# A change to a kernel

A Trainium2 kernel in raw Bass. Each change is traced through the code before it is run; then its result is given, and at the end why.

## The inputs

From the reference program:

~~~python
D_MODEL = 1024
BATCH = 1
SEQ = 512
DEPTH = 2
HEAD_DIM = 64
BLOCK = 128
EPS = 1e-6
NEG = -1e30
A_HEADS = 4
A_QK_DIM = 2 * HEAD_DIM
A_V_DIM = 2 * HEAD_DIM
B_HEADS = 8
B_KV_HEADS = 2
B_HALF_WINDOW = 128
C_PATTERNS = ((128, 1), (512, 4), (2048, 16))
C_HEADS_PER_GROUP = 4
C_HEADS = C_HEADS_PER_GROUP * len(C_PATTERNS)
D_HEADS = 12
D_Q_LORA = 384
D_KV_LORA = 256
D_NOPE = 64
D_ROPE = 32
D_V = 64
ROPE_THETA = 10000.0
NUM_BUCKETS = 32
MAX_DISTANCE = 1024
N_BIAS_HEADS = A_HEADS + B_HEADS
D_FF = -(-8 * D_MODEL // (3 * 256)) * 256
AB_IN = A_HEADS * (2 * A_QK_DIM + A_V_DIM) + (B_HEADS + 2 * B_KV_HEADS) * HEAD_DIM
AB_OUT = A_HEADS * A_V_DIM + B_HEADS * HEAD_DIM
CD_IN = 3 * C_HEADS * HEAD_DIM + D_Q_LORA + D_KV_LORA + D_ROPE
CD_OUT = C_HEADS_PER_GROUP * HEAD_DIM + D_HEADS * D_V
kernel_name = 'hybrid_diff_swa_dilated_mla_encoder'
_drawn_inputs = setup_inputs
def setup_inputs(seed: int = 0) -> dict:
    key = jax.random.key(seed)
    ks = jax.random.split(key, 24)
    f = jnp.float32
    ne = (DEPTH + 1) // 2
    no = DEPTH // 2
    def w(k, shape, fan_in):
        return jax.random.normal(k, shape, f) * fan_in ** -0.5
    def gain(k, shape):
        return 1.0 + 0.05 * jax.random.normal(k, shape, f)
    return {
        'x': jax.random.normal(ks[0], (BATCH, SEQ, D_MODEL), f),
        'bias_table': 0.3 * jax.random.normal(ks[1], (NUM_BUCKETS, N_BIAS_HEADS), f),
        'attn_norm': gain(ks[2], (DEPTH, D_MODEL)),
        'ffn_norm': gain(ks[3], (DEPTH, D_MODEL)),
        'final_norm': gain(ks[4], (D_MODEL,)),
        'ab_w_in': w(ks[5], (ne, D_MODEL, AB_IN), D_MODEL),
        'ab_lambda_q1': 0.1 * jax.random.normal(ks[6], (ne, HEAD_DIM), f),
        'ab_lambda_k1': 0.1 * jax.random.normal(ks[7], (ne, HEAD_DIM), f),
        'ab_lambda_q2': 0.1 * jax.random.normal(ks[8], (ne, HEAD_DIM), f),
        'ab_lambda_k2': 0.1 * jax.random.normal(ks[9], (ne, HEAD_DIM), f),
        'ab_subln': gain(ks[10], (ne, A_V_DIM)),
        'ab_sink': 0.5 * jax.random.normal(ks[11], (ne, B_HEADS), f),
        'ab_w_o': w(ks[12], (ne, AB_OUT, D_MODEL), AB_OUT),
        'cd_w_in': w(ks[13], (no, D_MODEL, CD_IN), D_MODEL),
        'cd_q_norm': gain(ks[14], (no, D_Q_LORA)),
        'cd_w_q_b': w(ks[15], (no, D_Q_LORA, D_HEADS * (D_NOPE + D_ROPE)), D_Q_LORA),
        'cd_kv_norm': gain(ks[16], (no, D_KV_LORA)),
        'cd_w_kv_b': w(ks[17], (no, D_KV_LORA, D_HEADS * (D_NOPE + D_V)), D_KV_LORA),
        'cd_w_o': w(ks[18], (no, CD_OUT, D_MODEL), CD_OUT),
        'ffn_w_gate': w(ks[19], (DEPTH, D_MODEL, D_FF), D_MODEL),
        'ffn_w_up': w(ks[20], (DEPTH, D_MODEL, D_FF), D_MODEL),
        'ffn_w_down': w(ks[21], (DEPTH, D_FF, D_MODEL), D_FF),
    }
def setup_inputs(seed=0):
    import zlib
    import numpy as np
    out = dict(_drawn_inputs(seed))
    spreads = {}
    factors = {'ab_lambda_q1': 3.417,
     'ab_lambda_k2': 8.0,
     'ab_sink': 8.0,
     'cd_q_norm': 8.0,
     'cd_kv_norm': 6.124}
    for name, (base, spread) in spreads.items():
        noise = np.random.default_rng([zlib.crc32(name.encode()), seed]).standard_normal(out[name].shape)
        drawn = base * np.exp(spread * noise) if base else spread * noise
        out[name] = __import__('jax').numpy.asarray(drawn.astype(out[name].dtype))
    for name, factor in factors.items():
        out[name] = (out[name] * factor).astype(out[name].dtype)
    return out
~~~

## The kernel

This version passes the check below. Parts that the changes do not touch are left out, as marked.

~~~python
import math
from contextlib import ExitStack
import numpy as np
import concourse.bass as bass
from concourse import mybir
F32 = mybir.dt.float32
F32R = mybir.dt.float32r
ALU = mybir.AluOpType
ACT = mybir.ActivationFunctionType
AX = mybir.AxisListType
P = 128
T = 512
DM = 1024
KC = DM // P
TB = T // P
D_FF = 2816
FC = D_FF // P
DOWN_HALF = FC // 2
HD = 64
# ... lines 20 to 25 left out
A_HEADS, B_HEADS = 4, 8
D_HEADS, D_NOPE, D_ROPE = 12, 64, 32
QC, KVC = 3, 2
D_TILES = QC + KVC
# ... lines 30 to 38 left out
U_LAT = U_C + N_C
N_LAT = QC + KVC + 2
U_D = U_LAT + N_LAT
# ... lines 42 to 45 left out
VECS = ((1024, 1, 1 << 20, 0, 4), (512, 1, 128, 4, 8), (384, 1, 64, 0, 4), (256, 4, 64, 4, 4), (256, 4, 127, 8, 4))
# ... lines 47 to 53 left out
def build_program(nc, io):
    with ExitStack() as ctx:
# ... lines 56 to 71 left out
        pn = sb("pn", [P, 2, T])
        tq = sb("tq", [P, 2, T + P])
        bias = sb("bias", [P, 2, 1024])
        og = sb("og", [P, 3, T])
# ... lines 76 to 86 left out
        neg_max = sb("neg_max", [P, 32])
# ... lines 88 to 111 left out
        s_bank = [pb("s0"), pb("s1")]
        t_bank = [pb("t0"), pb("t1")]
# ... lines 114 to 143 left out
        s_ready = sem("s_ready")
        scored = sem("scored")
        shift_ready = sem("shift_ready")
        exp_done = sem("exp_done")
        recip_done = sem("recip_done")
        part_done = sem("part_done")
        p_ready = sem("p_ready")
        t_ready = sem("t_ready")
        pt_hi = sem("pt_hi")
        t_free = sem("t_free")
# ... lines 154 to 191 left out
        def load_unit(sp, u, slot, name=None, first=None, j=None):
            if name is None:
                src, first = unit_source(u)
                at = src[u - first]
                static = True
            else:
                src = io[name]
                at = src[bass.ds(j, 1)].rearrange("a p n -> (a p) n")
                static = False
# ... lines 201 to 203 left out
        def prep_hi(act, u, slot, tiles, half=None):
# ... lines 205 to 209 left out
            act.activation(w_hi[:, slot, 0:n], raw[:, slot, 0:n], ACT.Copy).then_inc(w_hi_done, 1)
        def prep_lo(pool, u, slot, tiles):
            pool.wait_ge(w_hi_done, u + 1)
            n = tiles * P
            pool.tensor_tensor(w_lo[:, slot, 0:n], raw[:, slot, 0:n], w_hi[:, slot, 0:n].bitcast(F32),
                               ALU.subtract).then_inc(w_lo_done, 1)
# ... lines 216 to 241 left out
        def act_chunk(act, k, m, par, gain, with_xg=True, first_two=False):
# ... lines 243 to 245 left out
            if with_xg:
                g = gains[:, gain + m:gain + m + 1] if isinstance(m, int) else gains[:, bass.ds(m + gain, 1)]
                x_m, hi_m = chunk(xT, m), xg_chunk(0, m)
                act.activation(hi_m, x_m, ACT.Copy, scale=g).then_inc(xg_hi_done, 1)
# ... lines 250 to 254 left out
        def chunk(t, m):
            return t[:, m, :] if isinstance(m, int) else t[:, bass.ds(m, 1), :].rearrange("p a t -> p (a t)")
        def xg_chunk(part, m):
            return xg[:, part, m, :] if isinstance(m, int) else xg[:, part, bass.ds(m, 1), :].rearrange("p a t -> p (a t)")
        def dve_chunk_lo(dve, k, m, gain):
            dve.wait_ge(xg_hi_done, 8 * k + m + 1)
            g = gains[:, gain + m:gain + m + 1] if isinstance(m, int) else gains[:, bass.ds(m + gain, 1)]
            dve.scalar_tensor_tensor(xg_chunk(1, m), chunk(xT, m), g, xg_chunk(0, m).bitcast(F32),
                                     ALU.mult, ALU.subtract).then_inc(xg_lo_done, 1)
# ... lines 264 to 280 left out
            return (u // 3) % 2 if u < A_UNITS else (0 if u < U_QB else (u - U_QB) % 2)
        def b_keys(b):
            return max(0, b - 1), min(TB, b + 2)
# ... lines 284 to 290 stand in the diff
        def a_set(h, b):
            return 5 * h + b + 1
        def b_set(n):
            return A_SETS + n + 1
        def sync_program(sp):
# ... lines 296 to 304 left out
            def store_rows(v):
                length, _, _, first, heads = VECS[v]
                src = bass.AP(vec_dram.tensor, first * VEC_LEN + VEC_AT[v], [[VEC_LEN, heads], [0, P], [1, length]])
                dst = bass.AP(rep_dram.tensor, REP_AT[v], [[P * length, heads], [length, P], [1, length]])
                sp.dma_start(dst, src).then_inc(rows_stored[v], 16)
            def load_bias(v, head, slot, width, dst=None):
                length, _, _, first, _ = VECS[v]
                src = bass.AP(rep_dram.tensor, REP_AT[v] + (head - first) * P * length + P - 1,
# ... lines 313 to 323 left out
            for h in range(A_HEADS):
# ... lines 325 to 328 left out
                sp.wait_ge(scored, 8 * (h + 1))
# ... lines 330 to 334 left out
            for e in range(B_HEADS):
                for u in {0: (U_QB + 2, U_QB + 3), 2: (U_WO0,), 4: (U_WO0 + 1,)}.get(e, ()):
                    load_unit(sp, u, u % 2)
                if e + 2 < B_HEADS:
                    sp.wait_ge(scored, 8 * A_HEADS + 4 * (e + 1))
# ... lines 340 to 379 left out
        def pool_qk_lo(pool, i, u, dst):
            pool.wait_ge(qk_hi, i + 1)
            pool.tensor_tensor(dst[1], tq[:, u % 2, 0:T], dst[0].bitcast(F32), ALU.subtract).then_inc(qk_lo, 1)
# ... lines 383 to 385 left out
        def pool_evac_ab(pool, u):
            prep_lo(pool, u + 2, u % 2, KC)
            if kind_ab(u) != "v":
                pool_qk_lo(pool, qk_index(u), u, qk_dst(u))
        def pool_oc_lo(pool, c, src, before=0):
            pool.wait_ge(oc_hi, before + c + 1)
            pool.tensor_tensor(oc[:, 1, c, :], src, oc[:, 0, c, :].bitcast(F32), ALU.subtract).then_inc(oc_lo, 1)
        def pool_ab(pool):
# ... lines 394 to 397 left out
            for h in range(A_HEADS):
                for b in range(TB):
# ... lines 400 to 403 left out
                    if h >= 1 and b == 3:
                        pool_oc_lo(pool, h - 1, og[:, 1, :])
            for n in range(B_STEPS):
# ... lines 407 to 409 left out
                    pool_root(pool, A_HEADS)
                if n == 3:
# ... lines 412 to 419 stand in the diff
            pool_acc_start(pool, k)
            with pool.Fori(0, KC // 2) as i:
                for s in range(2):
                    prep_lo(pool, i * 2 + (u0 + s + 2), (u0 + s) % 2, KC)
# ... lines 424 to 427 left out
        def pool_ffn(pool, layer):
# ... lines 429 to 431 left out
            def hidden_lo(f, par):
                pool.wait_ge(h_hi, f + f0 + 1)
                pool.tensor_tensor(hid_chunk(1, f), pn[:, par, :], hid_chunk(0, f).bitcast(F32),
                                   ALU.subtract).then_inc(h_lo, 1)
            with pool.Fori(0, FC // 2 - 1) as i:
                for par in range(2):
                    f = i * 2 + par
                    prep_lo(pool, f * 2 + (u0 + 2), u0 % 2, KC)
                    prep_lo(pool, f * 2 + (u0 + 3), (u0 + 1) % 2, KC)
                    hidden_lo(f, par)
            for par in range(2):
                f = FC - 2 + par
                tiles = KC if par == 0 else DOWN_HALF
                prep_lo(pool, u0 + 2 * f + 2, u0 % 2, tiles)
                prep_lo(pool, u0 + 2 * f + 3, (u0 + 1) % 2, tiles)
# ... lines 447 to 464 left out
        def scalar_program(act):
# ... lines 466 to 468 left out
            act.dma_start(og[0:NB + 1, 0, :], io["one_hot"][:, VEC_AT[3]:VEC_LEN]).then_inc(consts_loaded, 16)
            act.dma_start(gains[:, :], io["gains"]).then_inc(consts_loaded, 16)
            act.dma_start(sink[:, :], bass.AP(io["sink"].tensor, 0, [[0, P], [1, B_HEADS]])).then_inc(consts_loaded, 16)
            act.dma_start(og[:, 1, 0:4 * HD], bass.AP(io["lambdas"].tensor, 0, [[0, P], [1, 4 * HD]])).then_inc(consts_loaded, 16)
# ... lines 473 to 484 left out
        def act_evac_ab(act, u):
            prep_hi(act, u + 2, u % 2, KC)
            if kind_ab(u) != "v":
                act.wait_ge(proj_t, u + 1)
                act.activation(qk_dst(u)[0], tq[:, u % 2, 0:T], ACT.Copy).then_inc(qk_hi, 1)
# ... lines 490 to 492 left out
        def act_set(act, n, dst, src):
            act.wait_ge(t_ready, n + 1)
            act.activation(dst, src, ACT.Copy).then_inc(pt_hi, 1)
        def bank3(bank, blocks, width=P):
            return bank[:, 0:blocks * width].rearrange("p (a t) -> p a t", a=blocks)
        def act_ab(act):
# ... lines 499 to 501 left out
            for h in range(A_HEADS):
                for b in range(TB):
                    n = 4 * h + b
                    for s in (2 * n, 2 * n + 1):
                        act.wait_ge(scored, s + 1)
# ... lines 507 to 509 left out
                    if b == 0:
                        act_set(act, a_set(h, -1), v_ab[:, h % 2, 0, :, :], bank3(t_bank[a_set(h, -1) % 2], TB))
# ... lines 512 to 515 left out
                    act_set(act, a_set(h, b), pt_ab[:, h % 2, 0, :, b * P:(b + 1) * P], bank3(t_bank[a_set(h, b) % 2], TB))
                    if h >= 1 and b == 3:
                        act_oc_a(act, h - 1)
            for n in range(B_STEPS):
# ... lines 520 to 527 stand in the diff
                        act.wait_ge(pv_done, A_HEADS - 1 + m // 4)
                    act_set(act, b_set(m), pt_ab[:, (m // 4) % 2, 0, ks:ke, b * P:(b + 1) * P],
                            bank3(t_bank[b_set(m) % 2], ke - ks))
                if n < B_TILES:
# ... lines 532 to 537 left out
                    act.activation(sc[:, s % 4, 0:w], sc[:, s % 4, 0:w], ACT.Exp, scale=-1.0,
                                   bias=neg_max[:, s % 8:s % 8 + 1], accum_out=row_sum[:, s % 8:s % 8 + 1])
                    act.activation(sink_exp[:, s % 8:s % 8 + 1], neg_max[:, s % 8:s % 8 + 1], ACT.Exp,
# ... lines 541 to 548 stand in the diff
                    act_evac_ab(act, U_QB + 1 + n // 8)
        def act_o_norm(act, h):
            act.wait_ge(pv_done, h + 1)
            if h >= 1:
                act.wait_ge(oc_lo, h)
            act.activation(og[:, 1, :], o_bank[:, :], ACT.Square)
            act.activation(og[:, 0, :], o_bank[:, :], ACT.Copy).then_inc(o_copied, 1)
        def act_oc_a(act, h):
            act.wait_ge(bc_used, 2 + h)
            act.activation(oc[:, 0, h, :], og[:, 1, :], ACT.Copy).then_inc(oc_hi, 1)
        def act_o_b(act, e):
            act.wait_ge(pv_done, A_HEADS + e + 1)
            if e % 2 == 0:
                act.wait_ge(oc_lo, A_HEADS + e // 2)
            half = e % 2
            act.activation(og[half * HD:(half + 1) * HD, 0, :], o_bank[0:HD, :], ACT.Copy).then_inc(o_copied, 1)
            if half:
                act.wait_ge(o_copied, A_HEADS + e + 1)
                act.activation(oc[:, 0, A_HEADS + e // 2, :], og[:, 0, :], ACT.Copy).then_inc(oc_hi, 1)
        def act_wo(act, layer):
# ... lines 569 to 572 left out
            def panel(m, s):
                prep_hi(act, m + (u0 + 2), (u0 + s) % 2, KC, half_of(m, u0 + 2, s))
                act_chunk(act, k, m, s, gain, first_two=isinstance(m, int) and m < 2)
# ... lines 576 to 583 left out
        def act_ffn(act, layer):
# ... lines 585 to 588 left out
            def hidden(f, par, u, tiles, half=None):
# ... lines 590 to 596 left out
                act.activation(hid_chunk(0, f), pn[:, par, :], ACT.Copy).then_inc(h_hi, 1)
# ... lines 598 to 603 left out
            for par in range(2):
                f = FC - 2 + par
                tiles = KC if par == 0 else DOWN_HALF
# ... lines 607 to 618 left out
            for m in (KC - 2, KC - 1):
                tiles = DOWN_HALF if m == KC - 2 else (KC if layer == 0 else 0)
                down(m, m % 2, u1 + 2 * m + 2, tiles)
        def vector_program(dve):
# ... lines 623 to 632 left out
            dve.scalar_tensor_tensor(lam[:, 4:5], lam[:, 3:4], LAMBDA_INIT, lam[:, 2:3], ALU.subtract, ALU.subtract).then_inc(lam_step, 1)
# ... lines 634 to 661 left out
        def dve_set(dve, n, dst_lo, src, dst_hi):
            dve.wait_ge(pt_hi, n + 1)
            dve.tensor_tensor(dst_lo, src, dst_hi.bitcast(F32), ALU.subtract).then_inc(t_free, 1)
        def score(dve, s, width, bank, bias_ap):
            dve.wait_ge(s_ready, s + 1)
            dve.tensor_tensor_reduce(out=sc[:, s % 4, 0:width], in0=bank[:, 0:width], in1=bias_ap, scale=-1.0, scalar=BIG,
                                     op0=ALU.add, op1=ALU.min, accum_out=neg_max[:, s % 8:s % 8 + 1]).then_inc(scored, 1)
        def dve_ab(dve):
            for u in range(3):
                dve_evac_ab(dve, u)
            for h in range(A_HEADS):
                dve.wait_ge(bias_loaded[h % 2], 16 * (h // 2 + 1))
                for b in range(TB):
                    n = 4 * h + b
                    for s in (2 * n, 2 * n + 1):
                        score(dve, s, T, s_bank[s % 2], bias[:, h % 2, 384 - b * P:384 - b * P + T])
# ... lines 678 to 687 left out
                    if b == 0:
                        k = a_set(h, -1)
                        dve_set(dve, k, v_ab[:, h % 2, 1, :, :], bank3(t_bank[k % 2], TB), v_ab[:, h % 2, 0, :, :])
# ... lines 691 to 694 left out
                    if h >= 1 and b == 2:
                        dve_diag(dve, h, og[:, 2, :])
# ... lines 697 to 700 left out
                    dve_set(dve, k, pt_ab[:, h % 2, 1, :, cols], bank3(t_bank[k % 2], TB), pt_ab[:, h % 2, 0, :, cols])
            for n in range(B_STEPS):
                if n == 0:
# ... lines 704 to 711 stand in the diff
                    ks, ke = b_keys(b)
                    w = (ke - ks) * P
                    head = e // 2 + 4 * (e % 2)
                    c = s % 8
                    if b == 0:
                        dve.wait_ge(bias_loaded[e % 2], 16 * ((A_HEADS + e) // 2 + 1))
                    j0 = (ks - b + 1) * P
                    score(dve, s, w, s_bank[s % 2], bias[:, e % 2, j0:j0 + w])
# ... lines 720 to 733 stand in the diff
                    cols = slice(b * P, (b + 1) * P)
                    dve_set(dve, k, pt_ab[:, (m // 4) % 2, 1, ks:ke, cols], bank3(t_bank[k % 2], ke - ks),
                            pt_ab[:, (m // 4) % 2, 0, ks:ke, cols])
                if n in (12, 20):
                    dve_evac_ab(dve, U_QB + 1 + n // 8)
        def dve_norm_b(dve, n):
            s = 8 * A_HEADS + n
            ks, ke = b_keys(n % 4)
            w = (ke - ks) * P
            c = s % 8
            dve.wait_ge(exp_done, s + 1)
            dve.tensor_tensor(row_sum[:, c:c + 1], row_sum[:, c:c + 1], sink_exp[:, c:c + 1], ALU.add).then_inc(part_done, 1)
            dve.wait_ge(part_done, 4 * A_HEADS + n + 1)
            dve.reciprocal(inv_sum[:, c:c + 1], row_sum[:, c:c + 1]).then_inc(recip_done, 1)
            dve.wait_ge(recip_done, 4 * A_HEADS + n + 1)
            dve.tensor_scalar(pn[:, n % 2, 0:w], sc[:, s % 4, 0:w], inv_sum[:, c:c + 1], None, ALU.mult).then_inc(p_ready, 1)
        def dve_o_norm(dve, h):
            dve.wait_ge(bc_ready, 2 + h)
            dve.scalar_tensor_tensor(og[:, 1, :], og[:, 0, :], sub_gain[:, 0:1], m_bank[:, :], ALU.mult,
                                     ALU.mult).then_inc(bc_used, 1)
        def dve_panel(dve, k, m, u_last, bank, gain, with_xg=True):
# ... lines 755 to 772 left out
        def dve_ffn(dve, layer):
# ... lines 774 to 778 left out
            def hidden(f, par, u, first=False):
# ... lines 780 to 814 left out
        def unit_step(pe, u, kc, tiles, bank, rhs, slot, free=None, chunks=None):
# ... lines 816 to 830 left out
        def pe_set(pe, n, src, blocks, identity=None):
            if n >= 2:
                pe.wait_ge(t_free, n - 1)
# ... lines 834 to 836 left out
            mm.then_inc(t_ready, 1)
        def pe_ab(pe):
# ... lines 839 to 847 left out
            for h in range(A_HEADS):
                pe.wait_ge(qk_lo, 2 * h + 2)
                for b in range(TB):
                    n = 4 * h + b
                    for m in range(2):
                        s = 2 * n + m
                        if s >= 2:
                            pe.wait_ge(scored, s - 1)
# ... lines 856 to 858 left out
                        three(pe, s_bank[s % 2][:, :], q[:, 0, cols], q[:, 1, cols], k[:, 0, :], k[:, 1, :],
                              True, True).then_inc(s_ready, 1)
# ... lines 861 to 875 left out
            for n in range(B_STEPS):
                if n == 0:
                    pe.wait_ge(proj_t, U_VB + 1)
                    pe_set(pe, b_set(-1), lambda c: tq[:, U_VB % 2, c * P:(c + 1) * P], TB)
# ... lines 880 to 882 left out
                if n < B_TILES:
# ... lines 884 to 889 left out
                    pe.wait_ge(scored, s - 1)
                    rows, cols, keys = slice(hd * HD, (hd + 1) * HD), slice(b * P, (b + 1) * P), slice(ks * P, ke * P)
                    q, k = q_ab[rows, j % 2], k_ab[rows, 0]
                    three(pe, s_bank[s % 2][:, 0:(ke - ks) * P], q[:, 0, cols], q[:, 1, cols], k[:, 0, keys], k[:, 1, keys],
                          True, True).then_inc(s_ready, 1)
# ... lines 895 to 898 left out
                    wo_tile(pe, 0, m, m, kc)
                if n == 1:
                    pe.wait_ge(o_copied, A_HEADS)
# ... lines 902 to 911 stand in the diff
        AHEAD = [(m, kc) for kcs in (range(KC - 2), (KC - 2,)) for m in range(2) for kc in kcs]
        def wo_ahead_b(n):
            first = B_TILES - 8
            if n < first or n > B_TILES + 2:
                return []
            if n < B_TILES:
                return AHEAD[n - first:n - first + 1]
            return AHEAD[8 + 2 * (n - B_TILES):8 + 2 * (n - B_TILES) + 2]
        def wo_tile(pe, layer, m, s, kc):
            u0 = (U_WO0, U_WO1)[layer]
            k = (1, 3)[layer]
            ahead = isinstance(m, int)
# ... lines 924 to 929 left out
        def pe_pv_a(pe, h):
            pe.wait_ge(t_free, a_set(h, 3) + 1)
# ... lines 932 to 937 left out
        def pe_pv_b(pe, e):
            pe.wait_ge(t_free, b_set(4 * e + 3) + 1)
            pe.wait_ge(o_copied, A_HEADS + e)
            cols = slice((e % 2) * HD, (e % 2 + 1) * HD)
            for kc in (0, 3, 1, 2):
                qs, qe = b_keys(kc)
                mm = three(pe, o_bank[0:HD, qs * P:qe * P], v_ab[:, 0, 0, kc, cols], v_ab[:, 0, 1, kc, cols],
                           pt_ab[:, e % 2, 0, kc, qs * P:qe * P], pt_ab[:, e % 2, 1, kc, qs * P:qe * P], kc == 0, kc == 2)
            mm.then_inc(pv_done, 1)
# ... lines 947 to 996 left out
        C_TILE_LIST = [(c, ti) for c in range(6) for ti in range(c_tiles(c))]
        S_C = 8 * A_HEADS + B_TILES
        S_D = S_C + len(C_TILE_LIST)
# ... lines 1000 to 1008 left out
        SET_D = at
# ... lines 1010 to 1044 left out
        v_d = region(R0 + 4096, 2, 2, TB, HD)
# ... lines 1046 to 1052 left out
        def sp_bias_c(sp, load_bias, e):
# ... lines 1054 to 1056 left out
            if e >= 2:
                sp.wait_ge(scored, S_C + c_last_tile(e - 2) + 1)
            else:
                sp.wait_ge(scored, S_C)
# ... lines 1061 to 1066 left out
        def sp_layer1(sp, load_bias):
# ... lines 1068 to 1077 left out
            sp.wait_ge(scored, S_D)
# ... lines 1079 to 1090 left out
        def pe_layer1(pe):
# ... lines 1092 to 1100 left out
            for t in range(len(C_TILE_LIST)):
# ... lines 1102 to 1106 left out
                pe.wait_ge(scored, s - 1)
# ... lines 1108 to 1116 left out
                mm.then_inc(s_ready, 1)
# ... lines 1118 to 1153 left out
            for kc in range(D_TILES):
                d_step(pe, 0, kc)
            pe.wait_ge(proj_t, PROJ_D + 2)
            pe_set(pe, SET_D, lambda x: tq[:, 1, x * P:(x + 1) * P], TB)
            pe_head_d(pe, 0, 0)
            pe_head_d(pe, 1, 1)
            with pe.Fori(1, D_HEADS // 2 - 2) as i:
                for par in range(2):
                    pe_head_d(pe, i * 2 + par, par)
# ... lines 1163 to 1168 stand in the diff
            for m, kc in AHEAD[9:]:
                wo_tile(pe, 1, m, m, kc)
            pe_pv_d(pe, last, 1)
# ... lines 1172 to 1177 left out
        def pe_pv_c(pe, t):
            c, g, hd, blocks = c_tile(t)
            pe.wait_ge(t_free, c_sets["t", t] + 1)
            pe.wait_ge(o_copied, PV_C + t)
            cols = slice(hd * HD, (hd + 1) * HD)
            v, pt = v_c[:, c % 2], pt_c[t % 2]
            for i, b in enumerate(blocks):
                out = o_bank[0:HD, b * P:(b + 1) * P]
# ... lines 1186 to 1190 left out
        def pe_comb(pe, p, step):
# ... lines 1192 to 1204 left out
            if step < 3:
                for hd in range(2):
                    pe.wait_ge(comb_diag, 6 * p + 2 * step + hd + 1)
                    mm = pe.matmul(m_bank[hd * HD:(hd + 1) * HD, :], ones[:, 0:HD], sc[:, 2 + hd, :], start=True, stop=True)
                mm.then_inc(comb_bc, 1)
        def d_step(pe, h, kc):
            u = h + U_D
            slot = (U_D + (h if isinstance(h, int) else 0)) % 2
            return d_step_at(pe, h, kc, slot)
        def d_step_at(pe, h, kc, slot):
            u = h + U_D
# ... lines 1216 to 1221 left out
            mm = three(pe, g_bank[0 if q else 1][:, :], w_h, w_l, lat[:, 0, kc, :], lat[:, 1, kc, :],
                       kc in (0, QC), kc in (QC - 1, D_TILES - 1))
            if kc == QC - 1:
                mm.then_inc(q_done, 1)
# ... lines 1226 to 1236 stand in the diff
            pe.wait_ge(t_free, n - 1)
            for c in range(blocks):
                mm = pe.transpose(bank[:, c * P:(c + 1) * P], src(c), ident[:, :])
            mm.then_inc(t_ready, 1)
        def d_tile_set(pe, h, par, b):
            pe.wait_ge(p_ready, h * 4 + (AB_TILES + b + 1))
            pe_set_at(pe, set_d(h, b), t_bank[set_d_par(par, b, is_last(h))], lambda x: pn[:, b % 2, x * P:(x + 1) * P], TB)
        def pe_pv_d(pe, h, par):
            pe.wait_ge(t_free, set_d(h, 3) + 1)
            pe.wait_ge(o_copied, h + PV_D)
            for kc in range(TB):
                mm = three(pe, o_bank[0:HD, :], v_d[:, par, 0, kc, :], v_d[:, par, 1, kc, :],
                           pt_d[:, par, 0, kc, :], pt_d[:, par, 1, kc, :], kc == 0, kc == TB - 1)
            mm.then_inc(pv_done, 1)
        def pe_head_d(pe, h, par):
            first, last = isinstance(h, int) and h == 0, is_last(h)
            nslot = (U_D + par + 1) % 2
            pe.wait_ge(qk_lo, h * 2 + (QK_D + 2))
            for b in range(TB):
                s = h * 4 + (S_D + b)
                bank = s_bank[(S_D + b) % 2]
                pe.wait_ge(exp_done, s - 1)
                cols = slice(b * P, (b + 1) * P)
                three(pe, bank[:, :], q_d[:, par, 0, cols], q_d[:, par, 1, cols], k_d[:, par, 0, :], k_d[:, par, 1, :],
                      True, True).then_inc(s_ready, 1)
                if not last:
# ... lines 1263 to 1279 stand in the diff
                j = u - U_C
                act.wait_ge(proj_t, T_AB + j + 1)
                act.activation(qk_dst_c(u)[0], tq_c[j % 2], ACT.Copy).then_inc(qk_hi, 1)
        def qk_dst_c(u):
# ... lines 1284 to 1286 left out
            return k_c[:, slot, 0, HD:HD + T], k_c[:, slot, 1, HD:HD + T]
        def act_layer1(act):
            for j in range(3):
                act_evac_c(act, U_C + j)
            for t in range(len(C_TILE_LIST)):
                c, g, hd, blocks = c_tile(t)
                act.wait_ge(scored, S_C + t + 1)
# ... lines 1294 to 1303 left out
                if C_TILE_LIST[t][1] == 0:
                    act_set(act, c_sets["v", c, 0], v_c[:, c % 2, 0, 0:TB, :], bank3(t_bank[c_sets["v", c, 0] % 2], TB))
                    if g == 0:
                        act_set(act, c_sets["v", c, 1], v_c[:, c % 2, 0, TB, :], t_bank[c_sets["v", c, 1] % 2][:, 0:P])
# ... lines 1308 to 1314 left out
            for c in range(N_LAT):
                u = U_LAT + c
                prep_hi(act, u + 2, u % 2, tiles_of(u + 2))
                if c < QC + KVC:
# ... lines 1319 to 1326 left out
                    act.activation(lat[:, 0, c, :], tq_c[(u - U_C) % 2], ACT.Copy).then_inc(qk_hi, 1)
# ... lines 1328 to 1332 left out
            for slot in range(2):
                ins = act.activation(k_d[:, slot, 0, :], og[:, 1, :], ACT.Copy)
# ... lines 1335 to 1337 left out
            prep_hi(act, U_D + 2, (U_D + 2) % 2, D_TILES)
            act_set(act, SET_D, v_d[:, 0, 0, :, :], bank3(t_bank[SET_D % 2], TB)[:, :, HD:P])
            act_head_d(act, 0, 0)
            act_head_d(act, 1, 1)
            with act.Fori(1, D_HEADS // 2 - 2) as i:
                for par in range(2):
                    act_head_d(act, i * 2 + par, par, i)
# ... lines 1345 to 1350 stand in the diff
            act_wo(act, 1)
            act_ffn(act, 1)
        def lat_sq_dst(c):
            return (sc[:, 1, :], sc[:, 0, :], sc[:, 0, :], og[:, 2, :], og[:, 1, :])[c]
# ... lines 1355 to 1357 left out
        def act_oc_c(act, p):
            act.wait_ge(mix_done, 3 * (p + 1))
            act.activation(oc[:, 0, p, :], mix[:, :], ACT.Copy).then_inc(oc_hi, 1)
        def act_o_c(act, t):
# ... lines 1362 to 1366 left out
            rows = slice(hd * HD, (hd + 1) * HD)
            if g == 0:
                cols = slice(blocks[0] * P, blocks[0] * P + 2 * P)
                act.activation(og[rows, 0, cols], o_bank[0:HD, cols], ACT.Copy).then_inc(o_copied, 1)
            else:
                act.activation(og[rows, g, :].rearrange("p (l s) -> p s l", s=4),
                               o_bank[0:HD, :].rearrange("p (s l) -> p s l", s=4), ACT.Copy).then_inc(o_copied, 1)
        def act_q_d(act, h, par):
            act.wait_ge(proj_t, h * 2 + (PROJ_D + 1))
            act.activation(q_d[:, par, 0, :], tq[:, 0, 0:T], ACT.Copy).then_inc(qk_hi, 1)
        def act_kv_d(act, h, par):
            act.wait_ge(proj_t, h * 2 + (PROJ_D + 2))
            act.activation(k_d[0:HD, par, 0, :], tq[0:HD, 1, 0:T], ACT.Copy).then_inc(qk_hi, 1)
        def act_pt_d(act, h, par, b):
            n = set_d(h, b)
            bank = t_bank[set_d_par(par, b, is_last(h))]
            act.wait_ge(t_ready, n + 1)
            act.activation(pt_d[:, par, 0, :, b * P:(b + 1) * P], bank3(bank, TB), ACT.Copy).then_inc(pt_hi, 1)
        def act_o_d(act, h, par, i=None):
            act.wait_ge(pv_done, h + (PV_D + 1))
            if par == 0:
                act.wait_ge(oc_lo, (10 + h // 2) if isinstance(h, int) else i + 10)
            act.activation(og[par * HD:(par + 1) * HD, 0, :], o_bank[0:HD, :], ACT.Copy).then_inc(o_copied, 1)
            if par:
                act.wait_ge(o_copied, h + (PV_D + 1))
                if isinstance(i, int):
                    dst = oc[:, 0, 2 + i, :]
                else:
# ... lines 1395 to 1430 stand in the diff
                i = qk_index_c(u)
                pool.wait_ge(qk_hi, i + 1)
                hi, lo = qk_dst_c(u)
                pool.tensor_tensor(lo, tq_c[(u - U_C) % 2], hi.bitcast(F32), ALU.subtract).then_inc(qk_lo, 1)
        def pool_layer1(pool):
# ... lines 1436 to 1443 left out
            for c in range(N_LAT):
                u = U_LAT + c
                prep_lo(pool, u + 2, u % 2, tiles_of(u + 2))
# ... lines 1447 to 1451 left out
                if c == 4:
                    pool.wait_ge(lat_sq, 5)
                    pool.wait_ge(lat_acc, 1)
                    pool.tensor_tensor(sc[:, 0, :], og[:, 2, :], og[:, 1, :], ALU.add).then_inc(lat_acc, 1)
                if c < QC + KVC:
                    pool.wait_ge(qk_hi, QK_LAT + c + 1)
                    pool.tensor_tensor(lat[:, 1, c, :], tq_c[(u - U_C) % 2], lat[:, 0, c, :].bitcast(F32),
                                       ALU.subtract).then_inc(qk_lo, 1)
# ... lines 1460 to 1464 left out
            for slot in range(2):
                ins = pool.tensor_tensor(k_d[:, slot, 1, :], og[:, 1, :], k_d[:, slot, 0, :].bitcast(F32), ALU.subtract)
            ins.then_inc(qk_lo, 1)
            pool_root(pool, 8)
            pool_qk_d(pool, 0, 0)
            prep_lo(pool, U_D + 2, (U_D + 2) % 2, D_TILES)
            pool_head_d(pool, 0, 0)
            pool_head_d(pool, 1, 1)
            with pool.Fori(1, D_HEADS // 2 - 2) as i:
                for par in range(2):
                    pool_head_d(pool, i * 2 + par, par, i)
            for h in range(D_HEADS - 4, D_HEADS):
                pool_head_d(pool, h, h % 2)
            pool_oc_lo(pool, D_HEADS // 2 + 1, og[:, 0, :], 8)
# ... lines 1479 to 1481 left out
        def pool_oc_lo_c(pool, p):
            pool_oc_lo(pool, p, mix[:, :], 8)
        def pool_qk_d(pool, h, par):
            pool.wait_ge(qk_hi, h * 2 + (QK_D + 1))
            pool.tensor_tensor(q_d[:, par, 1, :], tq[:, 0, 0:T], q_d[:, par, 0, :].bitcast(F32), ALU.subtract).then_inc(qk_lo, 1)
            pool.wait_ge(qk_hi, h * 2 + (QK_D + 2))
            pool.tensor_tensor(k_d[0:HD, par, 1, :], tq[0:HD, 1, 0:T], k_d[0:HD, par, 0, :].bitcast(F32),
# ... lines 1489 to 1499 stand in the diff
                    pool.wait_ge(oc_hi, i + (8 + 2))
                    dst = oc[:, 1, bass.ds(i + 1, 1), :].rearrange("p a t -> p (a t)")
# ... lines 1502 to 1507 stand in the diff
            if j >= 2 and kind_c(u - 2) != "v":
                dve.wait_ge(qk_lo, qk_index_c(u - 2) + 1)
            scale = HD ** -0.5 if kind_c(u) == "q" else 1.0
            dve.scalar_tensor_tensor(tq_c[j % 2], g_bank[j % 2][:, :], scale, rstd[:, :], ALU.mult, ALU.mult).then_inc(proj_t, 1)
        def dve_comb(dve, p, step):
            if step == 0:
# ... lines 1514 to 1521 left out
                for g in (1, 2):
                    out = nat[:, :].rearrange("p (s g h b) -> p g b s h", s=2, g=3, h=2)[:, g]
                    dve.tensor_reduce(out, picked[:, (g - 1) * HD:g * HD].rearrange("p (c s h b) -> p c s h b", c=TB, s=2, h=2),
                                      AX.X, ALU.add)
                dve.tensor_copy(nat_v[:, :, 0, :], stats[:, :].rearrange("p (r s g x) -> p r s g x", r=2, s=2, g=3)[:, p, :, 0, :]).then_inc(comb_step, 1)
                dve.wait_ge(comb_step, 7 * p + 2)
                dve.tensor_reduce(least[:, 0:8], nat_v[:, 0].rearrange("p g x -> p x g"), AX.X, ALU.min).then_inc(comb_step, 1)
                dve.wait_ge(comb_step, 7 * p + 3)
                w3 = comb_w[:, 0:24].rearrange("p (g x) -> p g x", g=3)
                dve.tensor_tensor(w3, least[:, 0:8].unsqueeze(1).broadcast_to([P, 3, 8]), nat_v[:, 0], ALU.subtract).then_inc(comb_diff, 1)
# ... lines 1532 to 1534 left out
                dve.tensor_reduce(least[:, 8:16], nat_v[:, 0].rearrange("p g x -> p x g"), AX.X, ALU.add).then_inc(comb_step, 1)
# ... lines 1536 to 1549 left out
            if step == 0:
                if p == 1:
                    dve.wait_ge(oc_lo, 9)
                dve.tensor_tensor(mix[:, :], og[:, 0, :], m_bank[:, :], ALU.mult).then_inc(mix_done, 1)
            else:
                dve.tensor_tensor(og[:, step, :], og[:, step, :], m_bank[:, :], ALU.mult).then_inc(mix_part, 1)
                dve.wait_ge(mix_part, 2 * p + step)
                dve.wait_ge(mix_done, 3 * p + step)
                dve.tensor_tensor(mix[:, :], mix[:, :], og[:, step, :], ALU.add).then_inc(mix_done, 1)
        def dve_bias_c(dve, e):
            g, slot = (e // 2) % 3, e % 2
            dve.wait_ge(bias_loaded[slot], 16 * c_bias_count(e))
            if g == 0:
                dve.memset(bias[:, slot, 0:HD], NEG)
                dve.memset(bias[:, slot, 1024 - HD:1024], NEG).then_inc(edges_closed, 1)
                dve.wait_ge(edges_closed, {0: 1, 1: 2, 6: 3, 7: 4}[e])
        def dve_layer1(dve):
# ... lines 1567 to 1577 left out
            for t in range(len(C_TILE_LIST)):
# ... lines 1579 to 1582 left out
                dve.wait_ge(s_ready, S_C + t + 1)
# ... lines 1584 to 1589 left out
                ins.then_inc(scored, 1)
# ... lines 1591 to 1630 left out
            dve.tensor_tensor(og[:, 1, :], tq_c[0], tq_c[1], ALU.add).then_inc(kpe_ready, 1)
# ... lines 1632 to 1638 left out
            dve.wait_ge(pt_hi, SET_D + 1)
            dve.tensor_tensor(v_d[:, 0, 1, :, :], bank3(t_bank[SET_D % 2], TB)[:, :, HD:P], v_d[:, 0, 0, :, :].bitcast(F32),
                              ALU.subtract).then_inc(t_free, 1)
            dve_head_d(dve, 0, 0)
            dve_head_d(dve, 1, 1)
            with dve.Fori(1, D_HEADS // 2 - 2) as i:
                for par in range(2):
                    dve_head_d(dve, i * 2 + par, par)
            for h in range(D_HEADS - 4, D_HEADS):
# ... lines 1648 to 1653 stand in the diff
            dve_ffn(dve, 1)
            n = NORM_AT[4]
            dve_mean(dve, n, DM)
# ... lines 1657 to 1671 left out
        def dve_kv_d(dve, h):
            dve.wait_ge(unit_done, h + (U_D + 1))
            dve.wait_ge(qk_lo, h * 2 + QK_D)
            dve.tensor_tensor(tq[:, 1, 0:T], g_bank[1][:, :], rstd[:, :], ALU.mult).then_inc(proj_t, 1)
        def dve_pt_d(dve, h, par, b):
            n = set_d(h, b)
            bank = t_bank[set_d_par(par, b, is_last(h))]
            cols = slice(b * P, (b + 1) * P)
            dve.wait_ge(pt_hi, n + 1)
            dve.tensor_tensor(pt_d[:, par, 1, :, cols], bank3(bank, TB), pt_d[:, par, 0, :, cols].bitcast(F32),
                              ALU.subtract).then_inc(t_free, 1)
        def dve_norm_d(dve, h, par, b):
            s = h * 4 + (S_D + b)
            n = h * 4 + (AB_TILES + b)
            c = (S_D + 4 * par + b) % 8
            dve.wait_ge(exp_done, s + 1)
            dve.reciprocal(inv_sum[:, c:c + 1], row_sum[:, c:c + 1]).then_inc(recip_done, 1)
            dve.wait_ge(recip_done, n + 1)
            dve.tensor_scalar(pn[:, b % 2, :], sc[:, b, :], inv_sum[:, c:c + 1], None, ALU.mult).then_inc(p_ready, 1)
        def dve_head_d(dve, h, par):
            first, last = isinstance(h, int) and h == 0, is_last(h)
# ... lines 1693 to 1717 stand in the diff
        @block.gpsimd
        def _(pool):
            gpsimd_program(pool)
# ... lines 1721 to 1828 left out
~~~

## The check

Each version is built for the chip and then run in the instruction-level simulator with its race detector on. The run must end, and the outputs must be finite and agree with the reference within bounds. A version can fail by a data race, a semaphore race, a deadlock, NaN or inf, wrong values, a read of memory that it has not written, or a refusal by the build. The simulator fills memory that was never written with NaN and refuses most reads of bytes that still belong to an earlier tile. The race detector takes semaphore waits and drains, with what follows from them, as order. Queue order serves between TensorE's matmuls and transposes, except in the row-tile case below; on another engine it does not order a compute instruction's write after an earlier compute instruction's read, whatever the distance. It also counts as data races, when nothing orders them, two engines on one PSUM bank and 32-partition quadrant, reads included; two matmuls from different row tiles of one tiling mode into one bank and quadrant; and two Pool instructions in which different Q7 cores both read or both write the same 16 partitions, the cores being counted from each operand's start partition. A wait on an engine's compute instruction covers its earlier compute instructions. Most reads of SBUF or PSUM bytes last written under another tensor's name are refused, padding included.

## Change 1, to the kernel above

~~~diff
--- before.py
+++ after.py
@@ -284,7 +284,7 @@
         AB_TILES = 4 * A_HEADS + 4 * B_HEADS
         A_SETS = 5 * A_HEADS
         B_TILES = 4 * B_HEADS
-        B_STEPS = B_TILES + 4
+        B_STEPS = B_TILES + 5
         N_PROJ = N_AB + N_C + N_LAT + 2 * D_HEADS
         QK_ALL = QK_AB + 12 + QC + KVC + 1 + 2 * D_HEADS
         ALL_TILES = AB_TILES + TB * D_HEADS
@@ -412,8 +412,8 @@
                     pool_oc_lo(pool, A_HEADS - 1, og[:, 1, :])
                 if n in (12, 20):
                     pool_evac_ab(pool, U_QB + 1 + n // 8)
-                if n >= 11 and n % 8 == 3:
-                    pool_oc_lo(pool, A_HEADS + (n - 11) // 8, og[:, 0, :])
+                if n >= 12 and n % 8 == 4:
+                    pool_oc_lo(pool, A_HEADS + (n - 12) // 8, og[:, 0, :])
         def pool_wo(pool, layer):
             k = (1, 3)[layer]
             u0 = (U_WO0, U_WO1)[layer]
@@ -520,8 +520,8 @@
                 if n == 0:
                     act_set(act, b_set(-1), v_ab[:, 0, 0, :, :], bank3(t_bank[b_set(-1) % 2], TB))
                     act_evac_ab(act, U_QB + 1)
-                if 2 <= n < B_TILES + 2:
-                    m = n - 2
+                if 3 <= n < B_TILES + 3:
+                    m = n - 3
                     b = m % 4
                     ks, ke = b_keys(b)
                     if b == 0:
@@ -541,8 +541,8 @@
                                    bias=sink[:, head:head + 1]).then_inc(exp_done, 1)
                 if n == 0:
                     act_o_norm(act, A_HEADS - 1)
-                if n >= 7 and n % 4 == 3:
-                    act_o_b(act, (n - 7) // 4)
+                if n >= 8 and n % 4 == 0:
+                    act_o_b(act, (n - 8) // 4)
                 if n == 3:
                     act_oc_a(act, A_HEADS - 1)
                 if n in (12, 20):
@@ -704,8 +704,6 @@
                     k = b_set(-1)
                     dve_set(dve, k, v_ab[:, 0, 1, :, :], bank3(t_bank[k % 2], TB), v_ab[:, 0, 0, :, :])
                     dve_evac_ab(dve, U_QB + 1)
-                if 1 <= n <= B_TILES:
-                    dve_norm_b(dve, n - 1)
                 if n < B_TILES:
                     e, b = n // 4, n % 4
                     s = 8 * A_HEADS + n
@@ -720,14 +718,16 @@
                     dve.wait_ge(scored, s + 1)
                     dve.tensor_scalar(neg_max[:, c:c + 1], neg_max[:, c:c + 1], neg_sink[:, head:head + 1], None,
                                       ALU.min).then_inc(shift_ready, 1)
+                if 1 <= n <= B_TILES:
+                    dve_norm_b(dve, n - 1)
                 if n == 1:
                     dve_mean(dve, A_HEADS, P)
                 if n == 2:
                     dve_diag(dve, A_HEADS, og[:, 2, :])
                 if n == 3:
                     dve_o_norm(dve, A_HEADS - 1)
-                if 2 <= n < B_TILES + 2:
-                    m = n - 2
+                if 3 <= n < B_TILES + 3:
+                    m = n - 3
                     b = m % 4
                     ks, ke = b_keys(b)
                     k = b_set(m)
@@ -902,10 +902,10 @@
                     pe_stat(pe, A_HEADS, og[:, 1, :])
                 if n == 2:
                     pe_broadcast(pe, A_HEADS, og[:, 2, :])
-                if n >= 6 and n % 4 == 2:
-                    pe_pv_b(pe, (n - 6) // 4)
-                if 1 <= n <= B_TILES:
-                    m = n - 1
+                if n >= 7 and n % 4 == 3:
+                    pe_pv_b(pe, (n - 7) // 4)
+                if 2 <= n < B_TILES + 2:
+                    m = n - 2
                     ks, ke = b_keys(m % 4)
                     pe.wait_ge(p_ready, 4 * A_HEADS + m + 1)
                     pe_set(pe, b_set(m), lambda c: pn[:, m % 2, c * P:(c + 1) * P], ke - ks)
@@ -1163,6 +1163,7 @@
             for h in range(D_HEADS - 4, D_HEADS):
                 pe_head_d(pe, h, h % 2)
             last = D_HEADS - 1
+            d_tile_set(pe, last, 1, 2)
             for m, kc in AHEAD[7:9]:
                 wo_tile(pe, 1, m, m, kc)
             d_tile_set(pe, last, 1, 3)
@@ -1226,11 +1227,11 @@
             if kc == D_TILES - 1:
                 mm.then_inc(unit_done, 1)
         def set_d(h, b):
-            if isinstance(h, int) and h == D_HEADS - 1 and b >= 2:
+            if is_last(h):
                 return SET_D + 5 * h + b + 1
-            return h * 5 + (SET_D + {0: 1, 1: 2, -1: 3, 2: 4, 3: 5}[b])
+            return h * 5 + (SET_D + {0: 1, -1: 2, 1: 3, 2: 4, 3: 5}[b])
         def set_d_par(h_par, b, last=False):
-            return (SET_D + h_par + ({0: 1, 1: 2, -1: 3, 2: 4, 3: 5}[b] - (1 if last and b >= 2 else 0))) % 2
+            return (SET_D + h_par + (b + 1 if last else {0: 1, -1: 2, 1: 3, 2: 4, 3: 5}[b])) % 2
         def is_last(h):
             return isinstance(h, int) and h == D_HEADS - 1
         def pe_set_at(pe, n, bank, src, blocks):
@@ -1263,17 +1264,17 @@
                     for kc in (range(QC), range(QC, D_TILES), (), ())[b]:
                         d_step_at(pe, h + 1, kc, nslot)
                 else:
-                    for m, kc in (AHEAD[0:3], AHEAD[3:5], (), AHEAD[5:7])[b]:
+                    for m, kc in (AHEAD[0:3], AHEAD[3:5], AHEAD[5:6], AHEAD[6:7])[b]:
                         wo_tile(pe, 1, m, m, kc)
-                if b == 0 and not first:
-                    d_tile_set(pe, h - 1, 1 - par, 3)
-                if b == 2 and not first:
-                    pe_pv_d(pe, h - 1, 1 - par)
+                if b < 2 and not first:
+                    d_tile_set(pe, h - 1, 1 - par, b + 2)
                 if b == 3 and not last:
                     pe.wait_ge(proj_t, h * 2 + (PROJ_D + 4))
                     pe_set_at(pe, set_d(h, -1), t_bank[set_d_par(par, -1)], lambda x: tq[:, 1, x * P:(x + 1) * P], TB)
-                if b >= 1:
-                    d_tile_set(pe, h, par, b - 1)
+                if b >= 2:
+                    d_tile_set(pe, h, par, b - 2)
+                if b == 3 and not first:
+                    pe_pv_d(pe, h - 1, 1 - par)
         def act_evac_c(act, u):
             prep_hi(act, u + 2, u % 2, tiles_of(u + 2))
             if kind_c(u) != "v":
@@ -1345,6 +1346,8 @@
             for h in range(D_HEADS - 4, D_HEADS):
                 act_head_d(act, h, h % 2)
             last = D_HEADS - 1
+            act_pt_d(act, last, 1, 1)
+            act_o_d(act, last - 1, 0, D_HEADS // 2 - 1)
             act_pt_d(act, last, 1, 2)
             act_pt_d(act, last, 1, 3)
             act_o_d(act, last, 1, D_HEADS // 2 - 1)
@@ -1395,36 +1398,36 @@
                     act.nop(nofuse=True)
                     dst = oc[:, 0, bass.ds(i + 2, 1), :].rearrange("p a t -> p (a t)")
                 act.activation(dst, og[:, 0, :], ACT.Copy).then_inc(oc_hi, 1)
+        def act_v_d(act, h, par):
+            act.wait_ge(t_ready, set_d(h - 1, -1) + 1)
+            act.activation(v_d[:, par, 0, :, :], bank3(t_bank[set_d_par(1 - par, -1)], TB)[:, :, HD:P],
+                           ACT.Copy).then_inc(pt_hi, 1)
         def act_head_d(act, h, par, i=None):
-            first, last = isinstance(h, int) and h == 0, is_last(h)
+            static = isinstance(h, int)
+            first, last = static and h == 0, is_last(h)
             for b in range(TB):
                 s = h * 4 + (S_D + b)
                 c = (S_D + 4 * par + b) % 8
-                if b < 2 and not first:
-                    act_pt_d(act, h - 1, 1 - par, 2 + b)
-                if b >= 2:
-                    if b == 2 and not (isinstance(h, int) and h < 2):
+                if b == 0 and not first:
+                    if not (static and h < 2):
                         act.wait_ge(pv_done, h + (PV_D - 1))
-                    act_pt_d(act, h, par, b - 2)
+                    act_v_d(act, h, par)
+                if b < 3 and not first:
+                    act_pt_d(act, h - 1, 1 - par, b + 1)
+                if b == 3:
+                    act_pt_d(act, h, par, 0)
                 act.wait_ge(scored, s + 1)
                 act.activation(sc[:, b, :], s_bank[(S_D + b) % 2][:, :], ACT.Exp, bias=neg_max[:, c:c + 1],
                                accum_out=row_sum[:, c:c + 1]).then_inc(exp_done, 1)
+                if b == 0 and not (static and h < 2):
+                    act_o_d(act, h - 2, par, h // 2 - 1 if static else i - 1)
                 if b == 1 and not last:
                     act_q_d(act, h + 1, 1 - par)
                 if b == 2 and not last:
                     act_kv_d(act, h + 1, 1 - par)
                     u = h + (U_D + 3)
-                    static = isinstance(h, int)
                     tiles = KC if static and h + 3 >= D_HEADS else D_TILES
                     prep_hi(act, u, (U_D + par + 3) % 2, tiles, None if static else i + (U_D + par + 3) // 2)
-                if b == 3 and not first:
-                    j = (h - 1) // 2 if isinstance(h, int) else (i - 1 if par == 0 else i)
-                    act_o_d(act, h - 1, 1 - par, j)
-                if b == 3 and not last:
-                    n = set_d(h, -1)
-                    act.wait_ge(t_ready, n + 1)
-                    act.activation(v_d[:, 1 - par, 0, :, :], bank3(t_bank[set_d_par(par, -1)], TB)[:, :, HD:P],
-                                   ACT.Copy).then_inc(pt_hi, 1)
         def pool_evac_c(pool, u):
             prep_lo(pool, u + 2, u % 2, tiles_of(u + 2))
             if kind_c(u) != "v":
@@ -1489,11 +1492,7 @@
                                ALU.subtract).then_inc(qk_lo, 1)
         def pool_head_d(pool, h, par, i=None):
             static = isinstance(h, int)
-            if not is_last(h):
-                pool_qk_d(pool, h + 1, 1 - par)
-                tiles = KC if static and h + 3 >= D_HEADS else D_TILES
-                prep_lo(pool, h + (U_D + 3), (U_D + par + 3) % 2, tiles)
-            if par == 0 and not (static and h == 0):
+            if par == 1 and not (static and h < 2):
                 if static:
                     pool_oc_lo(pool, 1 + h // 2, og[:, 0, :], 8)
                 else:
@@ -1502,6 +1501,10 @@
                     src = oc[:, 0, bass.ds(i + 1, 1), :].rearrange("p a t -> p (a t)")
                     pool.nop(nofuse=True)
                     pool.tensor_tensor(dst, og[:, 0, :], src.bitcast(F32), ALU.subtract).then_inc(oc_lo, 1)
+            if not is_last(h):
+                pool_qk_d(pool, h + 1, 1 - par)
+                tiles = KC if static and h + 3 >= D_HEADS else D_TILES
+                prep_lo(pool, h + (U_D + 3), (U_D + par + 3) % 2, tiles)
         def dve_evac_c(dve, u):
             j = u - U_C
             dve.wait_ge(unit_done, u + 1)
@@ -1648,6 +1651,7 @@
                 dve_head_d(dve, h, h % 2)
             last = D_HEADS - 1
             dve_norm_d(dve, last, 1, 3)
+            dve_pt_d(dve, last, 1, 1)
             dve_pt_d(dve, last, 1, 2)
             dve_pt_d(dve, last, 1, 3)
             dve_wo(dve, 1)
@@ -1693,25 +1697,24 @@
             for b in range(TB):
                 s = h * 4 + (S_D + b)
                 c = (S_D + 4 * par + b) % 8
+                dve.wait_ge(s_ready, s + 1)
+                dve.tensor_reduce(neg_max[:, c:c + 1], s_bank[(S_D + b) % 2][:, :], AX.X, ALU.max, negate=True).then_inc(scored, 1)
                 if b >= 1:
                     dve_norm_d(dve, h, par, b - 1)
                 elif not first:
                     dve_norm_d(dve, h - 1, 1 - par, 3)
-                dve.wait_ge(s_ready, s + 1)
-                dve.tensor_reduce(neg_max[:, c:c + 1], s_bank[(S_D + b) % 2][:, :], AX.X, ALU.max, negate=True).then_inc(scored, 1)
-                if b < 2 and not first:
-                    dve_pt_d(dve, h - 1, 1 - par, 2 + b)
-                if b >= 2:
-                    dve_pt_d(dve, h, par, b - 2)
+                if b == 0 and not first:
+                    dve.wait_ge(pt_hi, set_d(h - 1, -1) + 1)
+                    dve.tensor_tensor(v_d[:, par, 1, :, :], bank3(t_bank[set_d_par(1 - par, -1)], TB)[:, :, HD:P],
+                                      v_d[:, par, 0, :, :].bitcast(F32), ALU.subtract).then_inc(t_free, 1)
+                if b < 3 and not first:
+                    dve_pt_d(dve, h - 1, 1 - par, b + 1)
+                if b == 3:
+                    dve_pt_d(dve, h, par, 0)
                 if b == 1 and not last:
                     dve_q_d(dve, h + 1)
                 if b == 2 and not last:
                     dve_kv_d(dve, h + 1)
-                if b == 3 and not last:
-                    k = set_d(h, -1)
-                    dve.wait_ge(pt_hi, k + 1)
-                    dve.tensor_tensor(v_d[:, 1 - par, 1, :, :], bank3(t_bank[set_d_par(par, -1)], TB)[:, :, HD:P],
-                                      v_d[:, 1 - par, 0, :, :].bitcast(F32), ALU.subtract).then_inc(t_free, 1)
         @block.sync
         def _(sp):
             sync_program(sp)
~~~

### Trace

1. The hunks, in order.
- `B_STEPS` goes from 36 to 37.
- Pool: `pool_oc_lo` for B moves to n = 12, 20, 28, 36 (`oc_lo`, `og`).
- ACT: the B set handles m = n-3; `act_o_b` moves to n = 8, 12, ..., 36 (`pt_ab`, `o_bank`).
- DVE: `dve_norm_b(n-1)` moves after score n (`pn`, `sc`, `p_ready`); the set handles m = n-3.
- PE: PV moves to n = 7, 11, ..., 35; the transposes of `pn` handle m = n-2 (`t_bank`, `t_ready`).
- PE layer 1: an added `d_tile_set(pe, last, 1, 2)` after the head loop.
- `set_d` and `set_d_par`: the order becomes 0, -1, 1, 2, 3, and the last head has no -1.
- `pe_head_d`: sets lag by two tiles and PV moves to b = 3; the AHEAD slices are redistributed.
- ACT tail, `act_v_d` and `act_head_d`: copies come later, and `act_o_d(h-2)` runs at b = 0.
- `pool_head_d`: the oc part runs first, at odd heads.
- DVE tail and `dve_head_d`: reduce before norm, sets later.

2. B counts. PE's last set is m = 31 at n = 33, and ACT and DVE consume it at n = 34. PV e = 7 is at n = 35 and `act_o_b(7)` at n = 36, which is inside range(37). Pool at 12, 20, 28, 36 gives chunks 4 to 7. `act_o_b` for e = 1 is at n = 12 and precedes `act_evac_ab` on ACT; Pool does its evac and then waits for `oc_hi`. Both increments come without needing Pool's later instruction. Counts close.

3. Does the B pipeline block? At n = 10 PE scores tile 10 after `scored` of tile 8, then its set m = 8 waits `p_ready` 16+9, which DVE gives at step 9. It needs `t_free` >= b_set(8)-1 = 28, meaning set 27 (m = 6), which DVE frees at step 9. ACT at step 9 waits `t_ready` for m = 6, given at PE step 8. DVE step 9 needs `s_ready` for tile 9 and `exp_done` for tile 8, both earlier. PV e at PE step 4e+7 needs the set 4e+3 freed at DVE step 4e+6, and `o_copied` 4+e from `act_o_b(e-1)` at ACT step 4e+4. No cycle.

4. `pt_ab` reuse: ACT at m = 8 (step 11) waits `pv_done` >= 3+2 = 5, so PV of e = 0 (PE step 7) is done. This closes by `act.wait_ge(pv_done, A_HEADS - 1 + m // 4)`.

5. `sc` reuse: DVE score n writes `sc[:, s % 4]`, last read by norm(n-4) at step n-3. DVE's own `dve.wait_ge(scored, s + 1)` at step n-1 covers that earlier read. Closed.

6. `pn` reuse: is norm(k), writing `pn[:, k % 2, 0:w]`, ordered after PE's transposes of tile k-2?
- PE reads tile k-2 at step k, after its score k.
- DVE norm(k) runs at step k+1, now after `score`, which executes `dve.wait_ge(s_ready, s + 1)` for tile k+1. PE issues that matmul at step k+1, after set k-2. A wait on it covers the earlier transposes.
- Middle trip k = 10: set m = 8 at PE step 10, score 11 at PE step 11, DVE waits for score 11, then norm(10). Ordered.
- First trip k = 2: set 0 at PE step 2, score 3, then norm(2) at DVE step 3. Ordered.

7. Last trip, k = 31. Norm(31) runs at DVE step n = 32. There `if n < B_TILES:` is false, so there is no score and no `s_ready` wait. PE set m = 29 runs at PE step 31, after score 31 and `pe_pv_b(6)`, and reads `pn[:, 1, ...]`. Norm(31) writes `pn[:, 31 % 2, 0:w]`, the same slot. Tile 29 has b = 1, three blocks, columns 0:384; tile 31 has b = 3, keys 2 to 4, w = 256. Columns 0:256 overlap.

8. Which wait could order them?
- DVE step 31: `s_ready` for tile 31, posted by PE before set 29; norm(30) waits `exp_done` of tile 30; `dve_set` m = 28 waits `pt_hi` of set 28, whose transposes are PE step 30.
- DVE step 32, inside `dve_norm_b(31)`: `exp_done` for tile 31, then `part_done` and `recip_done`, both DVE's own.
- `exp_done` of tile 31 comes from ACT step 31. ACT there first did set m = 28, waiting `t_ready` of set 28. Set 29 is waited for only at ACT step 32. A few lines in ACT's `if n < B_TILES` body are left out (532 to 537); the printed code needs definitions of s, w and head and a wait on `shift_ready`, a DVE semaphore, there. No printed wait reaches set 29.
- PE's set 29 waits `p_ready` 16+30 (norm 29), and `t_free` for set 27. Neither depends on norm(31), and norm(31) does not depend on it.
So the write and the read are unordered. Before the change, set 29 was at PE step 30, ahead of score 31, and DVE's wait for score 31 covered it.

9. Is it also reachable in time? PE step 31 carries twelve PV matmul groups before set 29, while ACT and DVE need only exp 31 and a reciprocal. In any case the detector takes only waits and drains as order between these two engines, so the pair counts as a race.

10. D steady state. PE order for head h is set 0 at b = 2, -1 and 1 at b = 3, then 2 and 3 in head h+1 at b = 0, 1. `set_d` gives 5h+1 to 5h+5 in that order; ACT and DVE consume 0 at b = 3, then -1 and 1 at next b = 0, then 2, 3. For the last head b+1 gives 1 to 4, matching the tails. Numbers and banks agree.

11. D waits: set(h,1), number 5h+3, needs set(h,0) freed, done at DVE b = 3 after score 3, which PE posted earlier. `pe_pv_d(h-1)` at b = 3 needs set(h-1,3), freed at DVE b = 2. `act_o_d(h-2)` for even h waits `oc_lo` 10+(h-2)/2, supplied by Pool at head h-1. No deadlock. `v_d` reuse is covered by `act.wait_ge(pv_done, h + (PV_D - 1))`.

12. D `pn` tail: norm(last,3) after the loop writes `pn[:, 1, :]`. PE set(last,1) reads `pn[:, 1]` at PE b = 3, after score 3. DVE has waited only `s_ready` of score 3, `pt_hi` of set(last,0) and `exp_done` of tile 3. ACT at b = 3 had waited `t_ready` of set(last,0), from PE b = 2. The same hole appears; `dve_pt_d(last, 1, 1)`, which would carry the order, comes after the norm. Inside the loop norm(h-1,3) follows the next head's `s_ready` wait and is ordered.

13. Ranking. The pipeline terminates and its values are indexed consistently. The first fault is at the tail of the B loop, norm(31) against the transposes of tile 29 on `pn` slot 1; the same gap follows at the tail of the D heads. The forecast is a data race in SBUF, reported before any later symptom.

Verdict before the run: it fails with a data race (chance of passing: 5 in 100).

### Result

The version failed with a data race.

~~~text
RaceCondition: Single-core race (core 0)
WRITE(pn) without proper synchronization with prior op READ(pn) which is PE instruction #967, but this WRITE is only synchronized with PE instructions through #951.
Prior Instruction I-5886 :  PE Matmult wait:S[t_free]>=49 out=[dt.float32@t0_set:[[512, 128], [1, 128]]] in=[dt.float32@ident_set:[[128, 128], [1, 128]], dt.float32@pn_set+512:[[1024, 128], [1, 128]]] start_tensor_calc=True stop_tensor_calc=True is_transpose=True tile_size=(128, 128) tile_position=(0, 0) 
Current Instruction I-3489 : DVE TensorScalarPtr wait:S[recip_done]>=48 out=[dt.float32@pn_set+512:[[1024, 128], [1, 256]]] in=[dt.float32@sc_set+1536:[[2048, 128], [1, 256]], dt.float32@inv_sum_set+7:[[8, 128], [1, 1]]] op0=AluOpType.mult reverse0=False op1=AluOpType.bypass reverse1=False apply_transpose=False is_tensor_scalar_addr=False is_scalar_tensor_tensor=False is_tensor_tensor_scan=False negate_second_output=False  update:S[p_ready]++1
~~~

## Trying a fix

Steps 7 and 8 found this: `recip_done` 48 is norm(31), and `t_free` 49 guards set 50, tile 29, at `pn` offset 512. Step 12 names the D twin. A `t_ready` wait before each tail norm supplies the missing order and keeps the new schedule.

~~~diff
--- before.py
+++ after.py
@@ -720,4 +720,6 @@
                                       ALU.min).then_inc(shift_ready, 1)
                 if 1 <= n <= B_TILES:
+                    if n == B_TILES:
+                        dve.wait_ge(t_ready, b_set(n - 3) + 1)
                     dve_norm_b(dve, n - 1)
                 if n == 1:
@@ -1651,4 +1653,5 @@
                 dve_head_d(dve, h, h % 2)
             last = D_HEADS - 1
+            dve.wait_ge(t_ready, set_d(last, 1) + 1)
             dve_norm_d(dve, last, 1, 3)
             dve_pt_d(dve, last, 1, 1)
~~~

Waiting for `t_ready` 51 puts norm(31) after tile 29's transposes; the D wait does the same for set(last, 1). PE alone increments `t_ready`, in order. Neither awaited set needs the norm behind the wait: tile 29 needs norm(29) and set 48 freed, and set(last, 1) needs its own norm and set(last - 1, 3) freed, all earlier on DVE. The remaining risk is an ordering gap in layer 1 or in left-out lines that this early stop hid. Chance of passing: 85 in 100.

The patched version passed the check.

The run confirms that the B hunk removes the reported race and that the two waits together bring no deadlock or semaphore race; the patched version was not run on a chip. It cures the fault and undoes no line of the change. The D hunk was not run alone, so its need rests on the code. Standing before the whole norm, each wait also holds back the reciprocal, and in B the add, which touch no `pn`; that overlap is given up.

## Why change 1 failed

The rule that decides, from the check: a compute instruction's write needs a wait or drain that covers another engine's earlier compute read of the same bytes, and timing is no order. Before the change, both transposes came ahead of a score that DVE waited for. The Trainium skill's architecture page calls unsynchronised access to the same memory a real hazard, so a chip could transpose overwritten data; whether it does depends on timing, not run.

The trace in hindsight. The forecast of the trace was right, by the real cause, in steps 7 and 8.

One false count, in step 9: "twelve PV matmul groups". `pe_pv_b` loops over four `kc` values, so it has four `three` calls, likely twelve matmuls; the body of `three` is left out. Its "only exp 31 and a reciprocal" is short as well: `exp_done` comes with the sink's exponential, and `dve_norm_b` adds `sink_exp` before the reciprocal. The verdict needed neither. Step 11 is also too broad at h = 2: `pool_head_d` skips the oc part at head 1, and `oc_lo` >= 10 comes from `pool_oc_lo_c` for p = 1. Its conclusion stands.

Step 8 leaned on left-out ACT lines to say that no wait reaches set 29; the message settles that. Step 12's second gap is not named by the message, and the patched version closes it without a run that tests it alone. The pass also supports steps 3 and 11 on the absence of a deadlock, for code with the added waits.

To carry over. When a pipeline stage is moved a step later and a buffer's reuse is ordered only by another stage's wait, trace the drain trips where that wait is dropped, by a guard such as `if n < B_TILES` as in B, or by the end of the loop as after the last head in D. Check that some remaining wait still covers the last read of each slot.
